# A change to a kernel

A Trainium2 kernel in raw Bass. Each change is traced through the code before it is run; then its result is given, and at the end why.

## The inputs

From the reference program:

~~~python
D_MODEL = 1024
BATCH = 1
SEQ = 512
DEPTH = 1
CHUNK = 64
M_HEADS = 4
M_HEAD_DIM = D_MODEL // M_HEADS
M_WIDTH = M_HEADS * M_HEAD_DIM
CONV_K = 4
SGU_BLOCK = 128
SGU_GROUPS = 4
SGU_WIDTH = D_MODEL
SGU_GROUP_DIM = SGU_WIDTH // SGU_GROUPS
D_FF = 2816
PROJ_SIZES = (M_WIDTH, M_WIDTH, M_WIDTH, M_WIDTH, M_HEADS, M_HEADS, 2 * SGU_WIDTH, D_MODEL, D_MODEL)
N_PROJ = 4 * M_WIDTH + 2 * M_HEADS + 2 * SGU_WIDTH + 2 * D_MODEL
RMS_EPS = 1e-6
LN_EPS = 1e-5
HEAD_DIM = 64
N_SB_HEADS = 8
N_DIFF_HEADS = 4
N_DIFF_MAPS = 2 * N_DIFF_HEADS
SB_WIDTH = N_SB_HEADS * HEAD_DIM
DIFF_V_DIM = 2 * HEAD_DIM
DIFF_WIDTH = N_DIFF_HEADS * DIFF_V_DIM
DIFF_QK_WIDTH = N_DIFF_MAPS * HEAD_DIM
MIX_WIDTH = SB_WIDTH + DIFF_WIDTH
IN_PROJ_WIDTH = 3 * SB_WIDTH + 2 * DIFF_QK_WIDTH + DIFF_WIDTH
CONV_WIDTH = 3
PLE_DIM = 256
N_BUCKETS = 32
MAX_DISTANCE = 128
Q_BLOCK = 128
EPS = 1e-6
_drawn_inputs = setup_inputs
def setup_inputs(seed=0):
    out = dict(first_inputs(seed))
    for name, value in second_inputs(seed + 1).items():
        if name != "x":
            out[name + "_2"] = value
    return out
def setup_inputs(seed=0):
    import zlib
    import numpy as np
    out = dict(_drawn_inputs(seed))
    spreads = {}
    factors = {'mlstm_conv_b': 8.0,
     'mlstm_b_igate': 64.0,
     'mlstm_head_norm_g': 3.185,
     'sgu_norm_g': 3.767,
     'sgu_norm_b': 23.429,
     'ffn2_norm_g': 2.813,
     'lambda_q1_2': 6.979,
     'lambda_k1_2': 5.922,
     'lambda_q2_2': 180.032,
     'conv_b_2': 4.588,
     'g_ple_2': 7.865,
     'lambda_k2_2': 64.0}
    for name, (base, spread) in spreads.items():
        noise = np.random.default_rng([zlib.crc32(name.encode()), seed]).standard_normal(out[name].shape)
        drawn = base * np.exp(spread * noise) if base else spread * noise
        out[name] = __import__('jax').numpy.asarray(drawn.astype(out[name].dtype))
    for name, factor in factors.items():
        out[name] = (out[name] * factor).astype(out[name].dtype)
    return out
~~~

## The kernel

This version passes the check below. Parts that the changes do not touch are left out, as marked.

~~~python
from contextlib import ExitStack
import numpy as np
import concourse.bass as bass
from concourse import mybir
F32 = mybir.dt.float32
F32R = mybir.dt.float32r
ALU = mybir.AluOpType
ACT = mybir.ActivationFunctionType
AXX = mybir.AxisListType.X
OFF = [0, 512, 1024, 896]
ROFF = [896, 1024, 512, 0]
NEG = -1.0e30
NLE = "natural_log_exp_and_others"
NU = 312
MIX_ORDER = [("qk", 1), ("og", 0), ("og", 1), ("qk", 2), ("og", 2), ("og", 3), ("qk", 3),
             ("og", 4), ("og", 5), ("og", 6), ("og", 7)]
AO_ORDER = [0, 4, 1, 5, 2, 6, 7, 3]
ATT_ORDER = [("qk", 0), ("v", (0, 0)), ("qk", 1), ("v", (1, 0)), ("qk", 2), ("qk", 3), ("v", (0, 1)), ("qk", 4),
             ("v", (1, 1)), ("qk", 5), ("qk", 7), ("qk", 6)]
COLS = dict(g1=0, gmix=8, g2=16, gfin=24, ghead=32, gattn=40, gffn=48, gple=56, gfin2=64,
            cw=72, cb=136, cw2=152, cb2=284, gsub=328)
NCOL = 329
GATE_AT = {
# ... lines 24 to 28 left out
MIX_AT = {
# ... lines 30 to 43 left out
ATT_AT = {
# ... lines 45 to 67 left out
AO_AT = {
# ... lines 69 to 99 left out
def make_plan():
    plan = []
    def step(*s):
        plan.append(s)
    def shorts(text):
        for s in short_steps(text):
            plan.append(s)
    def split(u):
        if u < NU:
            step("split", u)
    def pair(st, p, u, at=None, evac=(), freed=None):
        for half in range(2):
            split(u + half + 2)
            for kk in range(4):
# ... lines 114 to 121 left out
                shorts((at or {}).get((u + half, kk), ""))
    def tgroup(st, c, u, extra=None):
        for uu in range(4):
            split(u + uu + 2)
            for kk in range(2):
                for i in range(4):
                    step("tg", st, c, u + uu, uu, kk, i)
                    for s in (extra or {}).get((uu, kk, i), ()):
                        step(*s)
    def ffn(f, gen, gnext, u, held, at, hook=None):
        waiting = []
        late = f == "c"
# ... lines 134 to 212 left out
    for kind, n in MIX_ORDER:
# ... lines 214 to 243 left out
    for kind, n in ATT_ORDER:
# ... lines 245 to 323 left out
    def __init__(self, sem, plan, **emits):
        self.sem, self.count = sem, {}
        for kind, *args in plan:
            if kind in emits:
                for key in emits[kind](*args):
                    key = key if isinstance(key, tuple) else (key,)
                    assert key not in self.count, key
                    self.count[key] = len(self.count) + 1
    def at(self, *key):
        return self.sem, self.count[key]
def build(nc, D, out):
    ctx = ExitStack()
    with ctx:
        _build(nc, D, out, ctx)
def _build(nc, D, out, ctx):
    plan = make_plan()
    def sem(name):
        return ctx.enter_context(nc.semaphore(name))
    def sb(name, shape, dt=F32, stack=None):
        return (stack or ctx).enter_context(nc.sbuf_tensor(name, shape, dt))
    cols = sb("cols", [128, NCOL])
    rc = sb("rc", [128, 8])
    gfa = sb("gfa", [128, 8])
    lamt = sb("lamt", [128, 8])
    eps6 = sb("eps6", [128, 1])
    eps5 = sb("eps5", [128, 1])
    rcs = sb("rcs", [128, 4, 4])
    sb("pad", [128, 88])
    x = sb("x", [128, 8, 512])
    xh = sb("xh", [128, 8, 512], F32R)
    xl = sb("xl", [128, 8, 512], F32R)
    wraw = sb("wraw", [128, 3, 1024])
    wh = sb("wh", [128, 3, 1024], F32R)
    wl = sb("wl", [128, 3, 1024], F32R)
    R = sb("R", [128, 512])
    R1 = sb("R1", [128, 512])
    ssq = sb("ssq", [128, 512])
    ssg = sb("ssg", [128, 512])
    ones = sb("ones", [128, 128])
    onesr = sb("onesr", [128, 128], F32R)
    ident = sb("ident", [128, 128])
    psum = ctx.enter_context(nc.psum_tensor("psum", [128, 4096], F32))
    def ffn_mem(tag, stack):
        sb(f"fpad{tag}", [128, 128], F32, stack)
        return (sb(f"hh{tag}", [128, 22, 512], F32R, stack), sb(f"hl{tag}", [128, 22, 512], F32R, stack),
                sb(f"ft{tag}", [128, 7, 512], F32, stack))
    tabs = ExitStack()
    hha, hla, tmpa = ffn_mem("a", tabs)
    oh = sb("oh", [32, 640], F32, tabs)
    rbt = sb("rbt", [32, 8], F32, tabs)
    e8 = sb("e8", [8, 640], F32, tabs)
    lr = sb("lr", [1, 4, 64], F32, tabs)
    tabs.close()
    mix = ExitStack()
    vh = sb("vh", [128, 4, 1024], F32R, mix)
    vl = sb("vl", [128, 4, 1024], F32R, mix)
    rows = sb("rows", [4, 2, 512], F32, mix)
    rowr = sb("rowr", [36, 2, 512], F32R, mix)
    sel = sb("sel", [36, 4, 128], F32R, mix)
    tmpm = sb("tmpm", [128, 4, 512], F32, mix)
    ccol = sb("ccol", [128, 32], F32, mix)
    bif = sb("bif", [4, 2], F32, mix)
    sb("mpad", [128, 88], F32, mix)
    sg = ExitStack()
    mg = sb("mg", [128, 8, 512], F32, sg)
# ... lines 389 to 410 left out
    at = ExitStack()
# ... lines 412 to 414 left out
    aq = sb("aq", [128, 3, 4, 512], F32R, at)
# ... lines 416 to 434 left out
    kxT = nc.dram_tensor("spill", [128, 8, 512], F32).ap()
    mgd = nc.dram_tensor("mgd", [128, 8, 512], F32).ap()
    e8d = nc.dram_tensor("e8d", [8, 640], F32).ap()
    e8r = nc.dram_tensor("e8r", [8, 128, 640], F32).ap()
# ... lines 439 to 444 left out
    PARTS = ((0, slice(0, 256)), (1, slice(0, 256)), (0, slice(256, 1024)), (1, slice(256, 1024)))
    HH, HL, TMP = dict(a=hha, b=hhb, c=hhc), dict(a=hla, b=hlb, c=hlc), dict(a=tmpa, b=tmpb, c=tmpc)
    hn = mo_ = x
    def bank(i):
        return psum[:, 512 * i:512 * i + 512]
    def col(name, j=0):
        return cols[:, COLS[name] + j:COLS[name] + j + 1]
    def tm(i):
        return tmpm[:, i, :] if i < 4 else tm2[:, i - 4, :]
    def em(h):
        return (R1 if h % 2 else ssg)[:, :]
    def quad(ap):
        return ap.rearrange("p (i t) -> p i t", i=4)
    def wide(c):
        return c.unsqueeze(2).to_broadcast([128, 4, 128])
    eye4 = ident[:, :].unsqueeze(1).to_broadcast([128, 4, 128])
    def pair_banks(st, p):
        if st in "abc":
# ... lines 463 to 474 left out
    def down_bank(j):
        return (j + 2) % 6
    EDGES = (128, 129, 136, 137, 234, 235)
    TG_BANKS = {("zv", 0): (4, 5, 0, 1), ("zv", 1): (2, 3, 7, 4), ("v", 0): (2, 3, 4, 5), ("v", 1): (6, 7, 0, 1)}
    PP_BANKS = (4, 5, 0, 1, 4, 5, 0, 1)
    RS_BANK = dict(g1=6, gmix=6, g2=6, gffn=6, gple=2)
    SV_BANKS = (7, 6)
    U0 = dict(a=0, b=138, c=236)
    QK_ORDER = [n for kind, n in ATT_ORDER if kind == "qk"]
    slot_of = {n: i % 3 for i, n in enumerate(QK_ORDER)}
    q_before = {n: (QK_ORDER[i - 3] if i >= 3 else None) for i, n in enumerate(QK_ORDER)}
    CHAINS = [[("S", 0, 0), ("S", 2, 0), ("D", 3), ("S", 4, 1), ("D", 7), ("S", 6, 1)],
              [("S", 0, 1), ("D", 1), ("S", 2, 1), ("S", 4, 0), ("D", 5), ("S", 6, 0)]]
    ctx_of = {h: c for c in range(2) for h in CHAINS[c]}
    head_before = {h: (CHAINS[c][i - 1] if i else None) for c in range(2) for i, h in enumerate(CHAINS[c])}
    bias_loads = {("D", 3): 1, ("D", 7): 2, ("D", 1): 1, ("D", 5): 2}
    MIX_PAIRS = [p for kind, n in MIX_ORDER for p in ([("qk", n, 0), ("qk", n, 1)] if kind == "qk" else [("og", n)])]
    QK_UNIT, u = {}, 204
    for kind, n in ATT_ORDER:
        if kind == "qk":
            QK_UNIT[n] = u
        u += 2
    att_before = {}
    last = None
    for kind, n in ATT_ORDER:
        att_before[kind, n] = last
        if (kind, n) != ("v", (0, 0)):
            last = (kind, n)
    def sig(name, **emits):
        return Sig(sem(name), plan, **emits)
    s_unit = sem("s_unit")
    s_wh, s_wl = sem("s_wh"), sem("s_wl")
    def unit_done(u):
        return s_unit, u + 1
    edge_p = sig("s_edge_p", pair=lambda st, p, u, half, kk: [(u, kk)] if u in EDGES and kk < 3 else [])
    def x_read(u, n):
        u += n // 4
        return edge_p.at(u, n % 4) if n % 4 < 3 else unit_done(u)
    def wh_done(u):
        return s_wh, u + 3
    def wl_done(u):
        return s_wl, u + 3
    s_w = [sem(f"s_w{i}") for i in range(3)]
    s_w0 = [sem(f"s_w0{i}") for i in range(2)] + s_w[0:2]
    s_par, s_g1 = sem("s_par"), sem("s_g1")
    s_x = [sem(f"s_x{j}") for j in range(8)]
    s_tb = sem("s_tb")
    s_misc, s_bif, s_spill, s_mg, s_p = (sem(n) for n in ("s_misc", "s_bif", "s_spill", "s_mg", "s_p"))
    s_mgb = [sem(f"s_mgb{j}") for j in range(8)]
    s_back = [sem(f"s_back{i}") for i in range(2)]
    s_b8 = [sem(f"s_b8{i}") for i in range(2)]
    s_out = [sem(f"s_out{j}") for j in range(8)]
    s_const = sem("s_const")
    xs_hi = sig("s_xs_hi", xs=lambda g, j: [(g, j)])
    xs_lo = sig("s_xs_lo", xs=lambda g, j: [(g, j)])
    sq = sig("s_sq", sq=lambda g, j: [(g, j)] if g == "g1" and j else [] if g == "g1" else
             [(g, j, "m"), (g, j)] if j else [(g, j)])
    sq1_a = sig("s_sq1_a", sq=lambda g, j: [j] if g == "g1" else [])
    sg_a = sig("s_sg_a", sg=lambda j: [j])
    sg_g = sig("s_sg_g", sg=lambda j: [j] if j else [])
    rs_p = sig("s_rs_p", rs=lambda g, i: {0: [(g, "cs")], 3: [(g, "sp")]}.get(i, []))
    rs_a = sig("s_rs_a", rs=lambda g, i: {1: [(g, "sqrt")], 4: [(g, "R")]}.get(i, []))
    rs_d = sig("s_rs_d", rs=lambda g, i: ({1: [(g, "rec")], 2: [(g, "diag")]} if g == "gmix"
                                          else {2: [(g, "R")]}).get(i, []))
    def three(f, p, plain, conv):
        return [(f, p, n) for n in (conv if f == "c" else plain)]
    ffn_d = sig("s_ffn_d", evac=lambda f, p: three(f, p, ["t"], ["t", "tv", "g1", "g2", "v1", "v2"]),
                fin=lambda f, p: [(f, p, "m"), (f, p, "l")])
    ffn_a = sig("s_ffn_a", evac=lambda f, p: three(f, p, ["act"], ["yg", "yv", "act"]),
                fin=lambda f, p: [(f, p, "h")])
    down_p = sig("s_down_p", down=lambda f, j, k, u: [(f, j)] if k == 21 and (22 * j + k) % 8 != 7 else [])
    down_d = sig("s_down_d", dnev=lambda f, j: [(f, j)] if f == "c" else [(f, j, "t"), (f, j)])
    tab_p = sig("s_tab_p", tab=lambda i: {1: ["e8"], 3: ["lr"]}.get(i, []))
    tab_a = sig("s_tab_a", tab=lambda i: {2: ["e0", "e1"], 4: ["exp"]}.get(i, []))
    tab_d = sig("s_tab_d", tab=lambda i: {2: ["lr"], 4: ["sum", "sub", "lam", "gs"]}.get(i, []))
    tab_g = sig("s_tab_g", tab=lambda i: {2: ["neg"]}.get(i, []))
    mix_g = sig("s_mix_g", mix=lambda: ["sel0", "sel", "zero", "wm", "on4"])
# ... lines 552 to 599 left out
    aq_d = sig("s_aq_d", aqev=lambda n, c: [(n, c, "s"), (n, c)])
# ... lines 601 to 604 left out
    def keys(table):
        return lambda *a: [(*a[:-1], n) for n in table.get(a[-1], [])]
    S_p = sig("s_S_p", S2=lambda n: [(n, b, k) for k in ("q2", "q0") for b in (1, 0)], S=keys({0: ["q2", "q0"], 5: ["c2", "c0"], 9: ["av"]}))
# ... lines 608 to 611 left out
    D_p = sig("s_D_p", D=keys({0: ["q03", "q02"], 3: ["q13", "q12"], 7: ["t0", "t1"], 10: ["av"], 12: ["cs"],
                               15: ["sp"]}))
# ... lines 614 to 624 left out
    pg_a = sig("s_pg_a", pgev=lambda j: [(j, "sig")] + [(j, "sq"), (j, "x")])
    pg_g = sig("s_pg_g", pgev=lambda j: [j] if 1 <= j < 7 else [])
    sum_p = sig("s_sum_p", sum=lambda i: ["sp"] if i else [])
    end_a = sig("s_end_a", last=lambda: ["ln", "R"])
    end_d = sig("s_end_d", last=lambda: [("x", j) for j in (0, 1, 3, 4, 6, 7)])
    end_g = sig("s_end_g", last=lambda: [("x", j) for j in (2, 5)])
    END_ORDER = (2, 0, 1, 3, 4, 5, 6, 7)
    def down_done(f, j):
        n = 22 * j + 21
        return unit_done(U0[f] + 44 + n // 8) if n % 8 == 7 else down_p.at(f, j)
    def pp_done(j):
        return unit_done(304 + j // 4) if j % 4 == 3 else pp_p.at(j)
    def head_free(h):
        return S_a.at(*h[1:], "o") if h[0] == "S" else D_a.at(h[1], "R")
    def bank67_free(before, c):
        kind, n = before
        return aq_d.at(n, c, "s") if kind == "qk" else av_d.at(*n, 2 * c + 1)
    def mo_done(k):
        return [S_a.at(2 * k, a, "o") for a in range(2)] if k < 4 else [D_d.at(2 * (k - 4) + 1, "o")]
    def part(e, i):
        u, r = PARTS[i]
        e.dma_start(wraw[:, u, r], units[u][:, r]).then_inc(s_w0[i], 16)
    block = ctx.enter_context(nc.Block())
    @block.sync
    def _(e):
        def load(u):
            e.dma_start(wraw[:, u % 3, :], units[u]).then_inc(s_w[u % 3], 16)
        for kind, *a in plan:
            if kind == "init":
                for j in range(8):
                    e.dma_start(x[:, j, :], D["xT"][:, j, :]).then_inc(s_x[j], 16)
                    if j == 1:
                        part(e, 3)
                    if j == 3:
                        load(2)
            elif (kind == "split" or (kind == "split0" and a[0] >= 2)) and \
                    (u := a[0] if kind == "split" else a[0] - 2) + 3 < NU:
                e.wait_ge(*wl_done(u))
                load(u + 3)
            elif kind == "last":
                for n, j in enumerate(END_ORDER):
                    if n % 2:
                        e.wait_ge(*(end_g if j in (2, 5) else end_d).at("x", j))
                        e.dma_start(out[:, j, :], x[:, j, :]).then_inc(s_out[j], 16)
                for j in END_ORDER:
                    e.wait_ge(s_out[j], 16)
    @block.scalar
    def _(e):
        table = [None]
        def act(dst, src, func, **kw):
            if func in (ACT.Exp, ACT.Ln):
                if table[0] != NLE:
                    e.preload_act_table_set(NLE)
                table[0] = NLE
            elif func not in (ACT.Copy, ACT.Identity, ACT.Square, ACT.Abs):
                table[0] = func
            return e.activation(dst, src, func, **kw)
        for kind, *a in plan:
            if kind == "init":
                e.dma_start(cols[:, 0:8], D["cols"][:, 0:8]).then_inc(s_g1, 16)
                for i in range(3):
                    part(e, i)
            elif kind == "split0":
                u, r = PARTS[a[0]]
                e.wait_ge(s_w0[a[0]], 16)
                act(wh[:, u, r], wraw[:, u, r], ACT.Copy).then_inc(s_wh, 1)
            elif kind == "sq" and a[0] == "g1":
                j = a[1]
                act(tmpa[:, j - 1, :] if j else ssq[:, :], x[:, j, :], ACT.Square).then_inc(sq1_a.sem, 1)
            elif kind == "split":
                u, = a
# ... lines 696 to 741 left out
            elif kind == "rs":
                g, i = a
                bk = bank(RS_BANK[g])
                if i == 1:
                    e.wait_ge(*rs_p.at(g, "cs"))
                    dst, src = (rc[:, 0:4], bk[:, 0:4]) if g == "gmix" else (R[:, :], bk)
                    act(dst, src, ACT.Sqrt, bias=eps6[:, 0:1], scale=1.0 / 1024).then_inc(rs_a.sem, 1)
                elif i == 4:
                    e.wait_ge(*rs_p.at(g, "sp"))
# ... lines 751 to 841 left out
            elif kind == "H":
# ... lines 843 to 857 left out
                elif s == 7:
# ... lines 859 to 862 left out
                    e.wait_ge(*h_p.at(h, "num"))
                    e.wait_ge(s_spill, 16)
                    act(hn[:, 2 * h, :], bank(0), ACT.Copy).then_inc(h_a.sem, 1)
            elif kind == "T":
# ... lines 867 to 883 left out
            elif kind == "nm":
# ... lines 885 to 891 left out
                elif i in (3, 6):
                    n, dst = ("R", R) if i == 3 else ("R1", R1)
                    e.wait_ge(*nm_p.at(n))
                    act(dst[:, :], bk, ACT.Copy).then_inc(nm_a.sem, 1)
            elif kind == "aqev":
                n, c = a
                t = tma[:, (2 * QK_ORDER.index(n) + c) % 3, :]
                e.wait_ge(*aq_d.at(n, c, "s"))
                m = q_before[n]
                if m is not None:
                    if m % 2:
                        e.wait_ge(*D_p.at(m, "q12"))
                    else:
                        e.wait_ge(*S_p.at(m, 0, "q0"))
                        e.wait_ge(*S_p.at(m, 1, "q0"))
                act(aq[:, slot_of[n], 2 * c, :], t, ACT.Copy).then_inc(aq_a.sem, 1)
            elif kind == "avev":
                m, half, c, u = a
# ... lines 910 to 915 left out
            elif kind == "S":
# ... lines 917 to 922 left out
                if s == 1:
                    for i, r in enumerate(parts):
                        e.wait_ge(*S_p.at(n, b, ("q2", "q0")[i]))
                        act(t[:, r], ps[:, r], ACT.Abs).then_inc(S_a.sem, 1)
                        e.wait_ge(*S_a.at(n, b, f"ab{i}"))
                        act(t[:, r], t[:, r], ACT.Exp, scale=-1.0).then_inc(S_a.sem, 1)
# ... lines 929 to 934 left out
                elif s == 6:
                    for i, r in enumerate(parts):
                        e.wait_ge(*S_p.at(n, b, ("c2", "c0")[i]))
                        act(z[:, r], ps[:, r], ACT.Exp).then_inc(S_a.sem, 1)
                elif s == 7:
                    for i, r in enumerate(parts):
                        e.wait_ge(*S_g.at(n, b, ("m2", "m0")[i]))
                        e.wait_ge(*S_p.at(n, b, "c0"))
                        act(hh[:, r], z[:, r], ACT.Copy).then_inc(S_a.sem, 1)
                elif s == 10:
                    e.wait_ge(*S_p.at(n, b, "av"))
                    e.wait_ge(s_spill, 32)
                    act(mo_[pp, n // 2, :], ps[pp, 0:512], ACT.Copy).then_inc(S_a.sem, 1)
            elif kind == "D":
                n, s = a
# ... lines 950 to 959 left out
                elif s == 8:
                    for i, r in enumerate((slice(0, 512), slice(512, 1280))):
                        e.wait_ge(*D_p.at(n, f"t{i}"))
                        act(hh[:, r], ps[:, r], ACT.Copy).then_inc(D_a.sem, 1)
                elif s == 11:
                    e.wait_ge(*D_p.at(n, "av"))
                    e.wait_ge(s_spill, 32)
                    act(mo_[:, 4 + n // 2, :], ps[:, 0:512], ACT.Copy).then_inc(D_a.sem, 1)
                    act(pm[0][:, 0:512], ps[:, 0:512], ACT.Square).then_inc(D_a.sem, 1)
                elif s == 13:
                    sc = mx[:, 20:24]
# ... lines 971 to 974 left out
                elif s == 16:
                    e.wait_ge(*D_p.at(n, "sp"))
                    act(pm[0][:, 0:512], ps[:, 512:1024], ACT.Copy).then_inc(D_a.sem, 1)
            elif kind == "psplit":
                k, = a
# ... lines 980 to 996 left out
            elif kind == "last":
                e.wait_ge(*sum_p.at("sp"))
                act(R1[:, :], bank(3), ACT.Ln, bias=eps6[:, 0:1], scale=1.0 / 1024).then_inc(end_a.sem, 1)
                e.wait_ge(*end_a.at("ln"))
                act(R1[:, :], R1[:, :], ACT.Exp, scale=-0.5).then_inc(end_a.sem, 1)
                for n, j in enumerate(END_ORDER):
                    if n % 2 == 0:
# ... lines 1004 to 1006 left out
    def _(e):
        def mul(dst, p, q):
            return e.tensor_tensor(dst, p, q, ALU.mult)
        def stt(dst, p, s, q, op0, op1):
            return e.scalar_tensor_tensor(out=dst, in0=p, scalar=s, in1=q, op0=op0, op1=op1)
        def low(dst, src, hi):
            return e.tensor_tensor(dst, src, hi.bitcast(F32), ALU.subtract)
        for kind, *a in plan:
# ... lines 1015 to 1094 left out
            elif kind == "tab" and a[0] == 4:
# ... lines 1096 to 1100 left out
                e.wait_ge(*tab_d.at("sub"))
                e.tensor_scalar(lamt[:, 5:6], lamt[:, 4:5], 0.8 - 0.6, None, ALU.subtract).then_inc(tab_d.sem, 1)
                e.tensor_scalar(lamt[:, 6:7], col("gsub"), 1.0 - (0.8 - 0.6), None, ALU.mult).then_inc(tab_d.sem, 1)
            elif kind == "zvev":
                c, i = a
                e.wait_ge(*zv_a.at(c, i))
                e.bn_stats(bst[:, i, 6 * c:6 * c + 6], zv[:, i, 512 * c:512 * c + 512]).then_inc(zv_d.sem, 1)
            elif kind == "ws":
                e.wait_ge(*ws_a.at("h"))
                low(wsl[:, :], wsr[:, :], wsh[:, :]).then_inc(ws_d.sem, 1)
                for k in range(8):
                    e.tensor_scalar(wif[:, k, :], wif[:, k, :], col("gmix", k), None, ALU.mult).then_inc(ws_d.sem, 1)
                e.wait_ge(*mix_g.at("zero"))
                sel2 = sel[:, :, :].rearrange("p h t -> p (h t)")
# ... lines 1115 to 1119 left out
            elif kind == "gmm":
                ri, rf = mg[0:4, 2, :], mg[0:4, 0, :]
                e.wait_ge(*gate_p.at("mm"))
                e.wait_ge(*rs_a.at("gmix", "R"))
                mul(ri, bank(6)[0:4, :], R[0:4, :]).then_inc(gate_d.sem, 1)
                mul(rf, bank(6)[32:36, :], R[32:36, :]).then_inc(gate_d.sem, 1)
                e.wait_ge(s_bif, 16)
                e.wait_ge(*gate_d.at("i0"))
                e.tensor_scalar(ri, ri, bif[:, 0:1], None, ALU.add).then_inc(gate_d.sem, 1)
                e.wait_ge(*gate_d.at("f0"))
                e.tensor_scalar(rf, rf, bif[:, 1:2], None, ALU.add).then_inc(gate_d.sem, 1)
            elif kind == "gate":
                i, = a
                ri, rf, rM, rm = mg[0:4, 2, :], mg[0:4, 0, :], rows[:, 0, :], rows[:, 1, :]
                if i == 1:
# ... lines 1135 to 1137 left out
                    e.wait_ge(*mix_g.at("on4"))
                    e.tensor_tensor_scan(rm, ssg[0:4, :], rf, 0.0, ALU.mult, ALU.add).then_inc(gate_d.sem, 1)
                elif i == 2:
                    e.wait_ge(*gate_d.at("F"))
# ... lines 1142 to 1219 left out
            elif kind == "H":
# ... lines 1221 to 1231 left out
                elif s == 7:
                    e.wait_ge(*h_p.at(h, "num"))
                    e.wait_ge(s_spill, 16)
                    e.tensor_copy(hn[:, 2 * h + 1, :], bank(1)).then_inc(h_d.sem, 1)
                    e.wait_ge(*h_a.at(h, "em"))
# ... lines 1237 to 1332 left out
            elif kind == "S":
# ... lines 1334 to 1337 left out
                for i, r in enumerate((slice(512, 1280), slice(0, 512))):
                    if s == 2:
                        e.wait_ge(*S_a.at(n, b, f"ln{i}"))
                        stt(t[:, r], ps[:, r], 0.0, t[:, r], ALU.max, ALU.add).then_inc(S_d.sem, 1)
                    elif s == 4:
                        e.wait_ge(*S_a.at(n, b, f"h{i}"))
# ... lines 1344 to 1347 left out
            elif kind == "D":
# ... lines 1349 to 1352 left out
                if s in (1, 4):
                    m = 0 if s == 1 else 1
                    e.wait_ge(s_b8[c], 32 * bias_loads["D", n])
                    for i in (3, 0, 1, 2):
                        w, k = 128 * (i + 1), 4 * m + i
                        r = slice(ROFF[i], ROFF[i] + w)
                        e.wait_ge(*D_p.at(n, f"q{m}3" if i == 3 else f"q{m}2"))
                        e.tensor_tensor_reduce(pm[m][:, r], ps[:, r], bb[:, m, 512 - w:512], 1.0, -3.0e38, ALU.add,
                                               ALU.max, mx[:, k:k + 1]).then_inc(D_d.sem, 1)
# ... lines 1362 to 1380 left out
                elif s == 9:
                    for i, r in enumerate((slice(0, 512), slice(512, 1280))):
                        e.wait_ge(*D_a.at(n, f"h{i}"))
                        low(ll[:, r], ps[:, r], hh[:, r]).then_inc(D_d.sem, 1)
                elif s == 13:
                    sc, r0 = mx[:, 20:24], mx[:, 16:20]
                    e.wait_ge(*D_p.at(n, "cs"))
                    e.wait_ge(*D_d.at(n, "r0"))
                    stt(sc, ps[:, 512:516], 1.0 / 128, r0, ALU.mult, ALU.mult).then_inc(D_d.sem, 1)
                    e.wait_ge(*D_d.at(n, "va"))
                    mul(sc, sc, r0).then_inc(D_d.sem, 1)
# ... lines 1392 to 1419 left out
            elif kind == "last":
                for j in (0, 1, 3, 4, 6, 7):
                    e.wait_ge(*end_a.at("R"))
                    e.wait_ge(*pg_a.at(j, "x"))
                    mul(x[:, j, :], x[:, j, :], R1[:, :]).then_inc(end_d.sem, 1)
    @block.gpsimd
    def _(e):
        for kind, *a in plan:
# ... lines 1428 to 1436 left out
            elif kind == "sq":
                g, j = a
                if g == "g1":
                    if j:
                        e.wait_ge(*xs_lo.at("g1", 7))
                        e.wait_ge(*sq1_a.at(j))
                        if j >= 2:
                            e.wait_ge(*sq.at(g, j - 1))
                        e.tensor_tensor(ssq[:, :], ssq[:, :], tmpa[:, j - 1, :], ALU.add).then_inc(sq.sem, 1)
                    continue
                if g in ("gmix", "gattn", "gple"):
# ... lines 1448 to 1453 left out
                if j == 0:
                    e.tensor_tensor(ssq[:, :], x[:, j, :], x[:, j, :], ALU.mult).then_inc(sq.sem, 1)
                else:
                    if j >= 2:
                        e.wait_ge(*sq.at(g, j - 1))
                    e.tensor_tensor(t, x[:, j, :], x[:, j, :], ALU.mult).then_inc(sq.sem, 1)
                    e.wait_ge(*sq.at(g, j, "m"))
                    e.tensor_tensor(ssq[:, :], ssq[:, :], t, ALU.add).then_inc(sq.sem, 1)
            elif kind == "sg" and a[0] >= 1:
                j, = a
                e.wait_ge(*sg_a.at(j))
                if j >= 2:
                    e.wait_ge(*sg_g.at(j - 1))
                e.tensor_tensor(ssg[:, :], ssg[:, :], tmpb[:, 5 + j % 2, :], ALU.add).then_inc(sg_g.sem, 1)
            elif kind == "tab" and a[0] == 0:
                e.dma_start(oh[:, :], D["onehot"]).then_inc(s_tb, 16)
# ... lines 1470 to 1478 left out
            elif kind == "mix":
# ... lines 1480 to 1496 left out
                e.memset(wsr[64:128, :].rearrange("p (g t) -> p g t", g=4)[:, :, 0:64], 0.0).then_inc(mix_g.sem, 1)
                e.dma_start(kxT, x[:, :, :]).then_inc(s_spill, 16)
                e.memset(ssg[0:4, :], 1.0).then_inc(mix_g.sem, 1)
            elif kind == "zuev":
                j, = a
# ... lines 1502 to 1548 left out
            elif kind == "upx":
                e.wait_ge(*ux_d.at(7))
                e.dma_start(kxT, x[:, :, :]).then_inc(s_spill, 16)
            elif kind == "S" and a[2] in (2, 6):
                n, b, s = a
# ... lines 1554 to 1563 left out
            elif kind == "D" and a[1] == "s":
# ... lines 1565 to 1568 left out
                for m in range(2):
                    src = bass.AP(e8r.tensor, (2 * (n // 2) + m) * 128 * 640 + 127, [[639, 128], [1, 512]])
                    e.dma_start(b8[:, c, m, :], src).then_inc(s_b8[c], 16)
            elif kind == "ple":
                e.wait_ge(*xs_lo.at("gple", 7))
# ... lines 1574 to 1581 left out
            elif kind == "last":
                for j in (2, 5):
                    e.wait_ge(*end_a.at("R"))
                    e.wait_ge(*pg_a.at(j, "x"))
                    e.tensor_tensor(x[:, j, :], x[:, j, :], R1[:, :], ALU.mult).then_inc(end_g.sem, 1)
    @block.tensor
    def _(e):
        def mm(dst, lhsT, rhs, start=True, stop=True, skip=False):
            return e.matmul(dst, lhsT, rhs, start=start, stop=stop, skip_group_check=skip)
        def mm3(dst, ah, al, bh, bl, start, stop, skip=False):
            mm(dst, ah, bh, start, False, skip)
            mm(dst, ah, bl, False, False, skip)
            return mm(dst, al, bh, False, stop, skip)
        def unread(b, n):
            for i in range(n):
                mm(b, onesr[:, :], onesr[:, :].unsqueeze(1).to_broadcast([128, 4, 128]))
        def col_sums(dst, src):
            for i in range(4):
                t = mm(dst[:, i:i + 1], src[:, 128 * i:128 * i + 128], ones[:, 0:1])
            return t
        def tiles(buf, u):
            return buf[:, u % 3, :].rearrange("p (t m) -> p t m", m=128)
        def wide_tiles(buf, u, t0, n):
            return buf[:, u % 3, 128 * t0:128 * (t0 + n)]
        GEN = dict(a="g1", b="g2", c="gffn", mo="mo", ao="ao", pg="gple")
        for kind, *a in plan:
# ... lines 1608 to 1694 left out
            elif kind == "rs":
                g, i = a
                bk = bank(RS_BANK[g])
                if i == 0:
                    e.wait_ge(*sq.at(g, 7))
                    (col_sums(bk, ssq) if g == "gmix" else mm(bk, ones[:, :], ssq[:, :])).then_inc(rs_p.sem, 1)
                elif i == 3:
                    e.wait_ge(*rs_d.at(g, "diag"))
                    mm(bk, ones[:, :], R[:, :]).then_inc(rs_p.sem, 1)
            elif kind == "tab" and a[0] == 1:
                e.wait_ge(s_tb, 48)
                mm(bank(6)[0:8, :], rbt[:, :], oh[:, 0:512])
                mm(bank(7)[0:8, 0:128], rbt[:, :], oh[:, 512:640]).then_inc(tab_p.sem, 1)
            elif kind == "tab" and a[0] == 3:
                e.wait_ge(*tab_d.at("lr"))
# ... lines 1710 to 1768 left out
            elif kind == "H":
                h, s = a
                z = psum[:, 0:1280]
                if s == "m":
                    if h:
                        e.wait_ge(*h_a.at(h - 1, "d"))
                    else:
                        e.wait_ge(*v_d.at(0, 0))
                        e.wait_ge(*sel_d.at("lo"))
                        e.wait_ge(*gate_d.at("rl"))
                    mm(bank(2), sel[:, h, :], rowr[:, 1, :]).then_inc(h_p.sem, 1)
                elif s == 0:
                    e.wait_ge(*h_a.at(h, "em"))
                    mm(bank(2), sel[:, h, :], rowr[:, 0, :]).then_inc(h_p.sem, 1)
                elif s == 3:
                    e.wait_ge(*q_d.at(h, 1, "l", 1))
# ... lines 1785 to 1815 left out
            elif kind == "T":
                h, s = a
                if s == 1:
                    e.wait_ge(*t_d.at(h, "add"))
                    mm(bank(7), ones[:, :], tm(4)).then_inc(t_p.sem, 1)
                elif s == 5:
                    e.wait_ge(*t_d.at(h, "sq"))
                    mm(bank(7), ones[:, :], tm(4)).then_inc(t_p.sem, 1)
            elif kind == "nm":
                i, = a
                if i == 0:
                    e.wait_ge(*sq.at("gattn", 7))
                    col_sums(bank(0), ssq)
                    e.wait_ge(*sg_g.at(7))
                    col_sums(bank(0)[:, 4:8], ssg).then_inc(nm_p.sem, 1)
                elif i == 2:
                    e.wait_ge(*nm_d.at("R"))
                    mm(bank(0), ones[:, :], R[:, :]).then_inc(nm_p.sem, 1)
                elif i == 5:
                    e.wait_ge(*nm_a.at("R"))
                    e.wait_ge(*nm_d.at("R1"))
                    mm(bank(0), ones[:, :], R1[:, :]).then_inc(nm_p.sem, 1)
            elif kind == "single":
                n, c, u, k = a
# ... lines 1840 to 1866 left out
            elif kind == "S2":
                n, = a
                q = aq[:, slot_of[n], :, :]
                e.wait_ge(*aq_d.at(n, 1))
                e.wait_ge(*av_d.at(0, 0, 3))
                e.wait_ge(*nm_a.at("R1"))
                for i in (1, 3, 2, 0):
                    for x_, y_ in ((2, 0), (2, 1), (3, 0)):
                        for b in (1, 0):
                            c = ctx_of["S", n, b]
                            o = 1536 * c + OFF[i]
                            pp = slice(64 * b, 64 * b + 64)
                            t = mm(psum[:, o:o + 512 - 128 * i], q[pp, x_, 128 * i:128 * i + 128],
                                   q[pp, y_, 128 * i:512], (x_, y_) == (2, 0) and i != 3, (x_, y_) == (3, 0), True)
                            if i in (2, 0) and (x_, y_) == (3, 0):
                                t.then_inc(S_p.sem, 1)
            elif kind == "S":
                n, b, s = a
                c = ctx_of["S", n, b]
                ps = psum[:, 1536 * c:1536 * c + 1280]
                q = aq[:, slot_of[n], :, :]
                hh, ll = ch[c], cl[c]
                pp = slice(64 * b, 64 * b + 64)
                if s == 0:
                    e.wait_ge(*aq_d.at(n, 1))
                    if head_before["S", n, b]:
                        e.wait_ge(*head_free(head_before["S", n, b]))
                    elif c == 1:
                        e.wait_ge(*av_d.at(0, 0, 3))
                    else:
                        e.wait_ge(*nm_a.at("R1"))
                    for i in (1, 3, 2, 0):
                        t = mm3(ps[:, OFF[i]:OFF[i] + 512 - 128 * i], q[pp, 2, 128 * i:128 * i + 128],
                                q[pp, 3, 128 * i:128 * i + 128], q[pp, 0, 128 * i:512], q[pp, 1, 128 * i:512],
                                i != 3, True, skip=True)
                        if i in (2, 0):
                            t.then_inc(S_p.sem, 1)
                elif s == 5:
                    if (n, b) == (6, 0):
                        unread(bank(2), 8)
                    for half, group in enumerate(((1, 3, 2), (0,))):
                        e.wait_ge(*S_d.at(n, b, f"l{half}"))
                        if (n, b, half) == (0, 1, 0):
                            e.wait_ge(*att_g.at("tri"))
                        for i in group:
                            dst = ps[:, OFF[i]:OFF[i] + 512 - 128 * i]
                            r = slice(OFF[i], OFF[i] + 512 - 128 * i)
                            mm(dst, tri[:, :], hh[:, r], False, False, True)
                            t = mm(dst, tri[:, :], ll[:, r], False, i == 3, True)
                            for j in range(i + 1, 4):
                                w = slice(OFF[j], OFF[j] + 512 - 128 * j)
                                dj = dst[:, 128 * (j - i):]
                                mm(dj, onesn[:, :], hh[:, w], False, False, True)
                                t = mm(dj, onesn[:, :], ll[:, w], False, j == 3, True)
                        t.then_inc(S_p.sem, 1)
                elif s == 9:
                    o = ps[:, 0:512]
                    if (n, b) == (6, 0):
                        unread(bank(2), 7)
                    for j in (1, 2, 3, 0):
                        e.wait_ge(*S_d.at(n, b, "x1" if j == 0 else "x0"))
                        e.wait_ge(*av_d.at(0, n // 4, j))
                        r = slice(OFF[j], OFF[j] + 512 - 128 * j)
                        w = slice(64 * (n - n % 2), 64 * (n - n % 2) + 128)
                        t = mm3(o[:, 128 * j:512], av[:, j, 0, w], avl[:, j, 0, w], hh[:, r], ll[:, r], j == 1, j == 0,
                                skip=True)
                    t.then_inc(S_p.sem, 1)
            elif kind == "D":
                n, s = a
                c, h = ctx_of["D", n], n // 2
                ps = psum[:, 1536 * c:1536 * c + 1280]
                q = aq[:, slot_of[n], :, :]
                hh, ll, pm0 = ch[c], cl[c], cz[c]
                if s in (0, 3):
                    m = 0 if s == 0 else 1
                    pp = slice(64 * m, 64 * m + 64)
                    if m == 0:
                        e.wait_ge(*aq_d.at(n, 1))
                        e.wait_ge(*head_free(head_before["D", n]))
                    else:
                        e.wait_ge(*D_d.at(n, "r02"))
                    for i in (3, 0, 1, 2):
                        w = 128 * (i + 1)
                        t = mm3(ps[:, ROFF[i]:ROFF[i] + w], q[pp, 0, 128 * i:128 * i + 128],
                                q[pp, 1, 128 * i:128 * i + 128], q[pp, 2, 0:w], q[pp, 3, 0:w], True, True)
                        if i in (3, 2):
                            t.then_inc(D_p.sem, 1)
                elif s == 7:
                    if n == 7:
                        e.wait_ge(*D_d.at(n, "r12"))
                    for j in range(4):
                        for i in range(3, j - 1, -1):
                            if n == 7 and j == 0 and i >= 2:
                                unread(bank(1), 7)
                            if j == 0 and i >= 2:
                                e.wait_ge(*D_d.at(n, "w3" if i == 3 else "w2"))
                            t = e.transpose(ps[:, OFF[j] + 128 * (i - j):OFF[j] + 128 * (i - j) + 128],
                                            pm0[:, ROFF[i] + 128 * j:ROFF[i] + 128 * j + 128], ident[:, :])
                        if j in (0, 3):
                            t.then_inc(D_p.sem, 1)
                elif s == 10:
                    o = ps[:, 0:512]
                    w = slice(128 * h, 128 * h + 128)
                    for j in range(4):
                        if j < 2:
                            e.wait_ge(*D_d.at(n, f"l{j}"))
                        e.wait_ge(*av_d.at(1, h // 2, j))
                        r = slice(OFF[j], OFF[j] + 512 - 128 * j)
                        t = mm3(o[:, 128 * j:512], av[:, j, 1, w], avl[:, j, 1, w], hh[:, r], ll[:, r], j == 0, j == 3)
                    t.then_inc(D_p.sem, 1)
                elif s == 12:
                    if n == 7:
                        unread(bank(1), 4)
                    e.wait_ge(*D_a.at(n, "sq"))
                    col_sums(ps[:, 512:1024], pm0).then_inc(D_p.sem, 1)
                elif s == 15:
                    e.wait_ge(*D_d.at(n, "dg"))
                    mm(ps[:, 512:1024], ones[:, :], pm0[:, 0:512]).then_inc(D_p.sem, 1)
            elif kind == "ao":
                p, n, u = a
# ... lines 1987 to 2027 left out
            elif kind == "sum":
# ... lines 2029 to 2032 left out
                else:
                    e.wait_ge(*pg_a.at(7, "sq"))
                    mm(bank(3), ones[:, :], tml[:, 1, :], False, True).then_inc(sum_p.sem, 1)
def _blocks(w):
    k, m = w.shape
    return w.reshape(k // 128, 128, m // 128, 128).transpose(0, 2, 1, 3)
def _units(w, order):
    b = _blocks(w)
    ks, ms = (np.array([o[i] for o in order]) for i in (0, 1))
    t = b[ks, ms].reshape(-1, 8, 128, 128).transpose(0, 2, 1, 3)
    return np.ascontiguousarray(t).reshape(-1, 128, 1024)
def _pairs(ms, ks=range(8)):
    return [(k, m) for m0, m1 in ms for k in ks for m in (m0, m1)]
def _groups(ms):
    return [(k, m) for g in ms for k in range(8) for m in range(g, g + 4)]
def _downs(nk, nm=8):
    return [(k, m) for m in range(nm) for k in range(nk)]
def _cols(v):
    return v.reshape(-1, 128).T
def _onehot():
    d = 511 - np.arange(640)
    e = np.maximum(d, 1).astype(np.float32)
    large = 16 + (np.log(e / np.float32(16)) / np.float32(np.log(8.0)) * 16).astype(np.int32)
    buck = np.where(d < 16, np.maximum(d, 0), np.minimum(large, 31))
    return (np.arange(32)[:, None] == buck[None, :]).astype(np.float32)
# ... lines 2058 to 2070 left out
    up = _pairs([(p, 22 + p) for p in range(22)])
# ... lines 2072 to 2078 left out
    for kind, n in MIX_ORDER:
# ... lines 2080 to 2082 left out
    for ks, ps in ((range(4), (0, 1)), (range(4, 8), (0, 1)), (range(8), (2, 3))):
# ... lines 2084 to 2090 left out
    for kind, n in ATT_ORDER:
# ... lines 2092 to 2099 left out
    for ks, ps in ((AO_ORDER[:4], (0, 1)), (AO_ORDER[4:], (0, 1)), (AO_ORDER, (2,)), (AO_ORDER, (3,))):
# ... lines 2101 to 2123 left out
def kernel(**inputs):
    import concourse.bacc as bacc
    from concourse.bass_utils import run_bass_kernel_spmd
    arrays = layout(inputs)
    nc = bacc.Bacc("TRN2", target_bir_lowering=False, num_devices=1)
    D = {k: nc.dram_tensor("in_" + k, v.shape, F32, kind="ExternalInput").ap() for k, v in arrays.items()}
    out = nc.dram_tensor("out_y", (128, 8, 512), F32, kind="ExternalOutput").ap()
    build(nc, D, out)
    r = run_bass_kernel_spmd(nc, [{"in_" + k: v for k, v in arrays.items()}], core_ids=[0])
    y = np.asarray(r.results[0]["out_y"])
    return np.ascontiguousarray(y.transpose(2, 1, 0)).reshape(1, 512, 1024)
~~~

## The check

Each version is built for the chip and then run in the instruction-level simulator with its race detector on. The run must end, and the outputs must be finite and agree with the reference within bounds. A version can fail by a data race, a semaphore race, a deadlock, NaN or inf, wrong values, a read of memory that it has not written, or a refusal by the build. The simulator fills memory that was never written with NaN and refuses most reads of bytes that still belong to an earlier tile.

## Change 1, to the kernel above

~~~diff
--- before.py
+++ after.py
@@ -349,16 +349,22 @@
     eps5 = sb("eps5", [128, 1])
     rcs = sb("rcs", [128, 4, 4])
     sb("pad", [128, 88])
-    x = sb("x", [128, 8, 512])
+    xs_ = ExitStack()
+    x = sb("x", [128, 8, 512], F32, xs_)
+    xs_.close()
+    xr = sb("xr", [128, 8, 512], F32R)
     xh = sb("xh", [128, 8, 512], F32R)
     xl = sb("xl", [128, 8, 512], F32R)
     wraw = sb("wraw", [128, 3, 1024])
     wh = sb("wh", [128, 3, 1024], F32R)
     wl = sb("wl", [128, 3, 1024], F32R)
     R = sb("R", [128, 512])
-    R1 = sb("R1", [128, 512])
-    ssq = sb("ssq", [128, 512])
-    ssg = sb("ssg", [128, 512])
+    rs_ = ExitStack()
+    R1 = sb("R1", [128, 512], F32, rs_)
+    ssq = sb("ssq", [128, 512], F32, rs_)
+    ssg = sb("ssg", [128, 512], F32, rs_)
+    rs_.close()
+    rr = sb("rr", [128, 3, 512], F32R)
     ones = sb("ones", [128, 128])
     onesr = sb("onesr", [128, 128], F32R)
     ident = sb("ident", [128, 128])
@@ -500,6 +506,9 @@
         att_before[kind, n] = last
         if (kind, n) != ("v", (0, 0)):
             last = (kind, n)
+    STACK = {1: (xr[:, 2, :], xr[:, 3, :], xr[:, 6, :], xr[:, 7, :]), 2: (None, None, xr[:, 6, :], xr[:, 7, :]),
+             3: (xr[:, 5, :], rr[:, 0, :], rr[:, 1, :], rr[:, 2, :]), 4: (None, None, xr[:, 6, :], xr[:, 7, :]),
+             5: (xr[:, 6, :], rr[:, 0, :], rr[:, 1, :], rr[:, 2, :])}
     def sig(name, **emits):
         return Sig(sem(name), plan, **emits)
     s_unit = sem("s_unit")
@@ -521,6 +530,7 @@
     s_tb = sem("s_tb")
     s_misc, s_bif, s_spill, s_mg, s_p = (sem(n) for n in ("s_misc", "s_bif", "s_spill", "s_mg", "s_p"))
     s_mgb = [sem(f"s_mgb{j}") for j in range(8)]
+    s_st = {n: sem(f"s_st{n}") for n in STACK}
     s_back = [sem(f"s_back{i}") for i in range(2)]
     s_b8 = [sem(f"s_b8{i}") for i in range(2)]
     s_out = [sem(f"s_out{j}") for j in range(8)]
@@ -649,6 +659,8 @@
     def _(e):
         def load(u):
             e.dma_start(wraw[:, u % 3, :], units[u]).then_inc(s_w[u % 3], 16)
+        def copy(dst, src):
+            return e.dma_start(dst.bitcast(F32), src.bitcast(F32))
         for kind, *a in plan:
             if kind == "init":
                 for j in range(8):
@@ -661,6 +673,28 @@
                     (u := a[0] if kind == "split" else a[0] - 2) + 3 < NU:
                 e.wait_ge(*wl_done(u))
                 load(u + 3)
+            elif kind == "aqev" and a[0] in STACK and a[1] == 1:
+                n = a[0]
+                q = aq[:, slot_of[n], :, :]
+                (sh_, sl_), mh = ((q[:, 0, :], q[:, 1, :]), q[:, 2, :]) if n % 2 else ((q[:, 2, :], q[:, 3, :]), q[:, 0, :])
+                up, dn = slice(0, 64), slice(64, 128)
+                e.wait_ge(*aq_d.at(n, 1))
+                e.wait_ge(s_spill, 32)
+                if n == 2:
+                    e.wait_ge(*D_p.at(1, "q12"))
+                elif n == 4:
+                    e.wait_ge(*S_p.at(2, 1, "q0"))
+                elif n == 5:
+                    e.wait_ge(*D_p.at(3, "q12"))
+                    e.wait_ge(*S_p.at(4, 1, "q0"))
+                for b in range(2):
+                    st, mv = STACK[n][2 * b:2 * b + 2]
+                    own, other = (up, dn) if b == 0 else (dn, up)
+                    if st is not None:
+                        copy(st[own, :], sh_[own, :]).then_inc(s_st[n], 16)
+                        copy(st[other, :], sl_[own, :]).then_inc(s_st[n], 16)
+                        copy(mv[own, :], mh[own, :]).then_inc(s_st[n], 16)
+                        copy(mv[other, :], mh[own, :]).then_inc(s_st[n], 16)
             elif kind == "last":
                 for n, j in enumerate(END_ORDER):
                     if n % 2:
@@ -1895,10 +1929,18 @@
                         e.wait_ge(*av_d.at(0, 0, 3))
                     else:
                         e.wait_ge(*nm_a.at("R1"))
+                    if n in STACK and b == 1:
+                        st, mv = STACK[n][2:]
+                        e.wait_ge(s_st[n], 64)
                     for i in (1, 3, 2, 0):
-                        t = mm3(ps[:, OFF[i]:OFF[i] + 512 - 128 * i], q[pp, 2, 128 * i:128 * i + 128],
-                                q[pp, 3, 128 * i:128 * i + 128], q[pp, 0, 128 * i:512], q[pp, 1, 128 * i:512],
-                                i != 3, True, skip=True)
+                        if n in STACK and b == 1:
+                            d = ps[:, OFF[i]:OFF[i] + 512 - 128 * i]
+                            mm(d, st[:, 128 * i:128 * i + 128], mv[:, 128 * i:512], i != 3, False, True)
+                            t = mm(d, q[pp, 2, 128 * i:128 * i + 128], q[pp, 1, 128 * i:512], False, True, True)
+                        else:
+                            t = mm3(ps[:, OFF[i]:OFF[i] + 512 - 128 * i], q[pp, 2, 128 * i:128 * i + 128],
+                                    q[pp, 3, 128 * i:128 * i + 128], q[pp, 0, 128 * i:512], q[pp, 1, 128 * i:512],
+                                    i != 3, True, skip=True)
                         if i in (2, 0):
                             t.then_inc(S_p.sem, 1)
                 elif s == 5:
@@ -1945,10 +1987,18 @@
                         e.wait_ge(*head_free(head_before["D", n]))
                     else:
                         e.wait_ge(*D_d.at(n, "r02"))
+                    if n in STACK:
+                        st, mv = STACK[n][2 * m:2 * m + 2]
+                        e.wait_ge(s_st[n], 64 * m + 64)
                     for i in (3, 0, 1, 2):
                         w = 128 * (i + 1)
-                        t = mm3(ps[:, ROFF[i]:ROFF[i] + w], q[pp, 0, 128 * i:128 * i + 128],
-                                q[pp, 1, 128 * i:128 * i + 128], q[pp, 2, 0:w], q[pp, 3, 0:w], True, True)
+                        if n in STACK:
+                            d = ps[:, ROFF[i]:ROFF[i] + w]
+                            mm(d, st[:, 128 * i:128 * i + 128], mv[:, 0:w], True, False)
+                            t = mm(d, q[pp, 0, 128 * i:128 * i + 128], q[pp, 3, 0:w], False, True)
+                        else:
+                            t = mm3(ps[:, ROFF[i]:ROFF[i] + w], q[pp, 0, 128 * i:128 * i + 128],
+                                    q[pp, 1, 128 * i:128 * i + 128], q[pp, 2, 0:w], q[pp, 3, 0:w], True, True)
                         if i in (3, 2):
                             t.then_inc(D_p.sem, 1)
                 elif s == 7:
~~~

### Trace

1. Hunks in order.
- Allocation: `x` is allocated and released, then `xr` [128, 8, 512] F32R takes its place. `R1`, `ssq`, `ssg` are likewise released and `rr` [128, 3, 512] F32R follows.
- `STACK`: stationary/moving pairs for n = 1..5 in `xr` slots 2, 3, 5, 6, 7 and in `rr`.
- `s_st`: five new semaphores.
- Sync: `copy`, plus an `aqev` branch for c = 1 with up to eight DMAs per n, each adding 16.
- PE, `S` s = 0: for n = 2, 4 with b = 1, two matmuls replace three, after `e.wait_ge(s_st[n], 64)`.
- PE, `D` s = 0, 3: for n = 1, 3, 5, two matmuls after `e.wait_ge(s_st[n], 64 * m + 64)`.

2. Space. `x` takes 8·512·4 = 16384 bytes and `xr` the same. The three row buffers take 6144 bytes, as does `rr`. `close()` before the next `sb` is the pattern already used by `tabs.close()` ahead of `mix`. Net growth is zero and the alias is exact: `rr[:, 0]` is `R1`, `rr[:, 1]` is `ssq`, `rr[:, 2]` is `ssg`.

3. Arithmetic. For `S`, the old product is q2·q0 + q2·q1 + q3·q0. With b = 1, `own` is partitions 64–127: `st` holds q2 there and q3 in 0–63, while `mv` holds q0 in both halves. The K = 128 product is q2·q0 + q3·q0, and the second matmul adds q2·q1. All three terms are present. For `D`, n odd, `sh_, sl_` are q0, q1 and `mh` is q2; the second matmul adds q0·q3. Shapes at i = 3 are [128, 128] by [128, 512] for D and [128, 128] by [128, 128] for S, within 512 columns. Start flags keep `i != 3` for S and True for D, as before, so the values are right if the operands have landed.

4. Is a copy legal? `dst.bitcast(F32)` and `src.bitcast(F32)` make both sides float32, so no DMA cast is requested; the Trainium skill's DMA page confines casts to the GpSimd queue and counts a float32r destination as one. Partition ranges are 0–63 and 64–127, carried in dim 0. Moving data to the other half by DMA is ordinary. Whether the builder objects to F32R operands whose last writer was a float32 DMA is not visible in the printed lines, and the Trainium skill does not say.

5. Are the `x` slots free? `e.wait_ge(s_spill, 32)` waits for the second spill, which is issued after `ux_d.at(7)`, so `x` has been read out to `kxT`. Afterwards slots 0–3 receive S0, S2, S4, S6 and slots 4–7 receive D1, D3, D5, D7.
- n = 1 uses 2, 3, 6, 7. Slot 2 is written by S4 only after `aqev` of n = 4. Its predecessor in aq is 1, so that `aqev` waits `D_p.at(1, "q12")`. This is ordered.
- n = 2 rewrites 6, 7 after `D_p.at(1, "q12")`, the last reader.
- n = 4 rewrites them after `S_p.at(2, 1, "q0")`.
- n = 3 uses slot 5, its own later output, and `rr`.
- n = 5 uses slot 6 after `S_p.at(4, 1, "q0")`, and `rr` after `D_p.at(3, "q12")`.
- Slot 7 gets D7, which follows S(4, 1) in chain 0.
The reads of `R1`, `ssq`, `ssg` between `nm` and the end of attention lie partly in left-out lines, so that part stays open.

6. Can `aq` be overwritten while copies read it? For n = 1, 3 and 5 the successor in the slot waits on `q12`, and PE reaches m = 1 only after s_st[n] ≥ 128, the total of all eight copies. For n = 2, successor 5 waits on q0 of both heads; the (2, 1) one sits behind ≥ 64, the total of four copies. n = 4 has the same form with successor 6. These close by counting to the full total.

7. Could the new sync waits stall weight loads? They sit on the same queue as `load(u + 3)`. For n = 2, sync holds until `D_p.at(1, "q12")`, and for n = 5 until `S_p.at(4, 1, "q0")`. Whether PE meets those before a unit whose load lies behind the branch depends on `ATT_AT`, lines left out. It is not decided here.

8. Now the count on `s_st[n]` for odd n. Take n = 1. In the loop `for b in range(2)`, b = 0 has `st` = `xr[:, 2, :]` and issues four copies; b = 1 has `st` = `xr[:, 6, :]` and issues four more. All eight do `.then_inc(s_st[n], 16)`, total 128. Nothing waits between the fourth and the fifth. PE at m = 0 executes `e.wait_ge(s_st[n], 64 * m + 64)`, which is ≥ 64, then reads `xr[:, 2, :]` and `xr[:, 3, :]`.

Does 64 mean the first four have landed? The Trainium skill's DMA page says each copy's 16 arrives as separate engine completions (with any remainder posted at once by the sequencer), that completion is not FIFO per issuing engine, and that two DMAs in flight on one semaphore can meet a threshold before the earlier one has landed. Here 64-partition copies spread over 16 engines, each posting +1. With three copies complete (48), the fourth lacking one engine (15) and the fifth having one completion (1), the sum is 64 and PE proceeds. The missing share belongs to the copy of `mh[own]` into `mv[dn]`, which the matmul reads. So a wait is met by different increments. n = 3 and n = 5 repeat it with `xr[:, 5]`/`rr[:, 0]` and `xr[:, 6]`/`rr[:, 0]`.

9. Does something else order it? PE at m = 0 also waits on `aq_d.at(n, 1)` and `head_free(...)`; for n = 1 and 5 neither depends on the copies. Sharing the sync queue does not order completions either. For n = 2, 4 only b = 1 copies exist, so 64 is the full total and those waits are sound. Elsewhere the code avoids this shape: `s_x[j]` and `s_out[j]` hold one semaphore per transfer, and `s_tb` is waited at 48 as one total.

10. Weighing. Algebra, space and slot reuse close. The partial threshold of 64 out of 128 in flight does not; it is present in the program for n = 1 and 5 on every schedule. The unread data behind it would be the companion data race, but the wait itself is the first fault met. A sync-queue stall or a builder objection to F32R writers is possible on unseen lines and ranks below. The forecast is a semaphore race on `s_st[1]` at D1's first score matmul.

Verdict before the run: it fails with a semaphore race (chance of passing: 17 in 100).

### Result

The version failed with a semaphore race.

~~~text
SemaphoreRace: PE (I-12487) waits for semaphore $133 s_st1 >= 64, which can be met by SP (I-488) (incremented it to 16), SP (I-489) (incremented it to 32), SP (I-490) (incremented it to 48), SP (I-491) (incremented it to 64) and also by SP (I-492) (incremented it to 80), SP (I-493) (incremented it to 96), SP (I-494) (incremented it to 112), SP (I-495) (incremented it to 128): on hardware the wait may pass after either.
~~~

## Trying a fix

Steps 8 and 9 found this fault: PE I-12487 waits for s_st1 >= 64, and although SP I-488 to I-491 make up that total, their b = 1 companions I-492 to I-495, already in flight, can fill it. Each half gets its own counter; n = 3 and 5 get the same.

~~~diff
--- before.py
+++ after.py
@@ -531,5 +531,5 @@
     s_misc, s_bif, s_spill, s_mg, s_p = (sem(n) for n in ("s_misc", "s_bif", "s_spill", "s_mg", "s_p"))
     s_mgb = [sem(f"s_mgb{j}") for j in range(8)]
-    s_st = {n: sem(f"s_st{n}") for n in STACK}
+    s_st = {(n, b): sem(f"s_st{n}_{b}") for n in STACK for b in range(2) if STACK[n][2 * b] is not None}
     s_back = [sem(f"s_back{i}") for i in range(2)]
     s_b8 = [sem(f"s_b8{i}") for i in range(2)]
@@ -692,8 +692,8 @@
                     own, other = (up, dn) if b == 0 else (dn, up)
                     if st is not None:
-                        copy(st[own, :], sh_[own, :]).then_inc(s_st[n], 16)
-                        copy(st[other, :], sl_[own, :]).then_inc(s_st[n], 16)
-                        copy(mv[own, :], mh[own, :]).then_inc(s_st[n], 16)
-                        copy(mv[other, :], mh[own, :]).then_inc(s_st[n], 16)
+                        copy(st[own, :], sh_[own, :]).then_inc(s_st[n, b], 16)
+                        copy(st[other, :], sl_[own, :]).then_inc(s_st[n, b], 16)
+                        copy(mv[own, :], mh[own, :]).then_inc(s_st[n, b], 16)
+                        copy(mv[other, :], mh[own, :]).then_inc(s_st[n, b], 16)
             elif kind == "last":
                 for n, j in enumerate(END_ORDER):
@@ -1932,5 +1932,5 @@
                     if n in STACK and b == 1:
                         st, mv = STACK[n][2:]
-                        e.wait_ge(s_st[n], 64)
+                        e.wait_ge(s_st[n, b], 64)
                     for i in (1, 3, 2, 0):
                         if n in STACK and b == 1:
@@ -1990,5 +1990,5 @@
                     if n in STACK:
                         st, mv = STACK[n][2 * m:2 * m + 2]
-                        e.wait_ge(s_st[n], 64 * m + 64)
+                        e.wait_ge(s_st[n, m], 64)
                     for i in (3, 0, 1, 2):
                         w = 128 * (i + 1)
~~~

Eight counters replace five, and each receives exactly four increments of 16, so every wait at 64 needs all four copies of its half. `q12` still follows both waits of an odd n, so slot reuse stays ordered. Three more semaphores must fit among the 256 on the core, of which some are reserved. The greater risk is a fault the first one hid: unseen reads of R1, ssq or ssg against the copies into `rr`, or a stall of weight loads behind the new sync waits. These keep the odds moderate. Chance of passing: 66 in 100.

The patched version passed the check.

The pass confirms that a total of 64 per half removes the race on `s_st`, and shows no second fault behind it, though the patched version was not run on a chip. The patch cures the fault and adds no wait. It gives up only three more semaphores, for the second halves of n = 1, 3 and 5; the stacked products and the overlap of the two halves stay. No other printed line waits on or increments `s_st`.

## Why change 1 failed

The deciding rule is on the Trainium skill's DMA page: a copy's 16 comes as separate engine completions, and copies in flight on one semaphore can fill each other's count. Before the change the score matmuls read `aq` directly behind `aq_d.at(n, 1)`, with no DMA between.

A run on a chip could read stale operands too: the skill page reports stale data seen on trn2, in one test program, from this sharing. This kernel on a chip was not run.

The trace in hindsight. Step 8 decided it, and its sum recounts correctly.

Step 6 is false in one part: "For n = 1, 3 and 5 the successor in the slot waits on `q12`". `QK_ORDER` is 0, 1, 2, 3, 4, 5, 7, 6, so n = 1 is followed by 4 and n = 3 by 7, while n = 5, at index 5, has no successor.

Steps 4, 5 and 7 left doubts on the F32R writers, unseen row-buffer reads and the sync-queue stall, resting on unseen behaviour or lines. The patched version keeps those copies, slots and sync waits and passed, so the check raises none of them; that settles nothing about the chip.

To carry over. When several DMAs share one semaphore, add up for each wait every increment that is ordered neither after the wait nor after the increments it counts. Where that sum exceeds the threshold, the wait does not show that the earlier copies landed.
